# A change to a kernel

A Trainium2 kernel in Tile for eight cores. Each change is traced through the code before it is run; then its result is given, and at the end why.

## The inputs

From the reference program:

~~~python
D_MODEL = 1024
BATCH = 1
SEQ = 256
DEPTH = 2
N_A_LAYERS = DEPTH // 2
N_B_LAYERS = DEPTH - N_A_LAYERS
EPS = 1e-6
GLA_HEADS = 4
GLA_QK_TOT = D_MODEL // 2
GLA_V_TOT = D_MODEL
GLA_DK = GLA_QK_TOT // GLA_HEADS
GLA_DV = GLA_V_TOT // GLA_HEADS
GLA_GATE_RANK = 16
GLA_TAU = 16.0
GLA_CHUNK = 64
GLA_SPLITS = [GLA_QK_TOT, 2 * GLA_QK_TOT, 2 * GLA_QK_TOT + GLA_V_TOT, 2 * GLA_QK_TOT + 2 * GLA_V_TOT]
GLA_IN_TOT = 2 * GLA_QK_TOT + 2 * GLA_V_TOT + GLA_GATE_RANK
FOX_HD = 64
FOX_HEADS = D_MODEL // FOX_HD
FOX_BLOCK = 128
KV_SPLITS = [D_MODEL, 2 * D_MODEL]
KV_TOT = 2 * D_MODEL + FOX_HEADS
PEER_HEADS = 8
PEER_KEYS = 128
PEER_N = PEER_KEYS * PEER_KEYS
PEER_TOPK = 16
PEER_DHALF = 128
PEER_DQ = 2 * PEER_DHALF
PEER_CHUNK = 128
kernel_name = "yoco_gla_fox_peer_hybrid"
_drawn_inputs = setup_float32
def setup_float32(seed: int = 0) -> dict:
    key = jax.random.key(0)
    ks = jax.random.split(key, 20)
    f32 = jnp.float32
    D = D_MODEL
    nrm = lambda k, shp, sc: jax.random.normal(k, shp, f32) * sc
    return {
        'x': nrm(ks[0], (BATCH, SEQ, D), 1.0),
        'norm_mix': 1.0 + nrm(ks[1], (DEPTH, D), 0.02),
        'norm_ffn': 1.0 + nrm(ks[2], (DEPTH, D), 0.02),
        'gla_w_in': nrm(ks[3], (N_A_LAYERS, D, GLA_IN_TOT), D ** -0.5),
        'gla_w_g2': nrm(ks[4], (N_A_LAYERS, GLA_GATE_RANK, GLA_QK_TOT), GLA_GATE_RANK ** -0.5),
        'gla_b_g': nrm(ks[5], (N_A_LAYERS, GLA_QK_TOT), 0.5),
        'gla_norm_o': 1.0 + nrm(ks[6], (N_A_LAYERS, GLA_V_TOT), 0.02),
        'gla_w_o': nrm(ks[7], (N_A_LAYERS, GLA_V_TOT, D), 0.5 * GLA_V_TOT ** -0.5),
        'kv_norm': 1.0 + nrm(ks[8], (D,), 0.02),
        'kv_w': nrm(ks[9], (D, KV_TOT), D ** -0.5),
        'fox_b_f': jax.random.uniform(ks[10], (FOX_HEADS,), f32, 1.0, 4.0),
        'fox_w_q': nrm(ks[11], (N_B_LAYERS, D, D), D ** -0.5),
        'fox_w_o': nrm(ks[12], (N_B_LAYERS, D, D), 0.5 * D ** -0.5),
        'peer_w_q': nrm(ks[13], (DEPTH, D, PEER_HEADS * PEER_DQ), D ** -0.5),
        'peer_sub_keys': nrm(ks[14], (DEPTH, PEER_HEADS, 2, PEER_KEYS, PEER_DHALF), PEER_DHALF ** -0.5),
        'peer_u': nrm(ks[15], (DEPTH, PEER_N, D), D ** -0.5),
        'peer_v': nrm(ks[16], (DEPTH, PEER_N, D), PEER_HEADS ** -0.5),
        'norm_final': 1.0 + nrm(ks[17], (D,), 0.02),
    }
def setup_float32(seed=0):
    import zlib
    import numpy as np
    out = dict(_drawn_inputs(seed))
    spreads = {}
    factors = {'kv_norm': 4.488, 'norm_final': 2.874}
    for name, (base, spread) in spreads.items():
        noise = np.random.default_rng([zlib.crc32(name.encode()), seed]).standard_normal(out[name].shape)
        drawn = base * np.exp(spread * noise) if base else spread * noise
        out[name] = __import__('jax').numpy.asarray(drawn.astype(out[name].dtype))
    for name, factor in factors.items():
        out[name] = (out[name] * factor).astype(out[name].dtype)
    return out
def setup_inputs():
    return {k: jnp.asarray(v).astype(jnp.bfloat16) for k, v in setup_float32(0).items()}
~~~

## The kernel

This version passes the check below. Parts that the changes do not touch are left out, as marked.

~~~python
from contextlib import ExitStack
from concourse import mybir
import concourse.bass as bass
BF = mybir.dt.bfloat16
F32 = mybir.dt.float32
HF = mybir.dt.float16
I32 = mybir.dt.int32
ALU = mybir.AluOpType
AF = mybir.ActivationFunctionType
AX = mybir.AxisListType
GROUP = [list(range(8))]
SP = ("core_a", "core_b", "hbm")
HEAD = ("core_a", "core_b")
EPS = 1e-6
LOGEXP = "natural_log_exp_and_others"
GELU = "gelu_and_others"
FLIGHT = 3 << 18
def input_shard_spec():
    return {
        "peer_u": (None, SP, None),
        "peer_v": (None, SP, None),
        "peer_w_q": (None, None, SP),
        "peer_sub_keys": (None, SP, None, None, None),
        "gla_w_g2": (None, None, HEAD),
        "gla_b_g": (None, HEAD),
        "gla_norm_o": (None, SP),
        "fox_w_q": (None, None, SP),
        "fox_b_f": (SP,),
    }
SWITCH = 6.0
FILL, WARM_FROM = 0.9, 1.0
EXPN = ((0, 0), (1, 0))
SAME = {"DVE": 0.14, "ACT": 0.1}
PE_COL, PE_TICK, PE_BUSY = 0.00052, 3.413, 3060
LOOK = 0.5
class Op:
    def __init__(self, eng, cost, run, reads, writes, seq, table=None):
        self.eng, self.cost, self.run, self.seq, self.table = eng, cost, run, seq, table
        self.reads, self.writes = reads, writes
        self.deps, self.succs, self.gates = set(), set(), []
        self.extra = 0.0
        self.result = None
        self.alts = None
        self.xfer, self.paced, self.size = 0.0, False, 0
        self.out, self.fill = None, 0
def region(ap):
    t, dims = ap.tensor, [list(d) for d in ap.ap]
    size = mybir.dt.size(ap.dtype)
    pitch = dims[0][0]
    if pitch <= 0:
        return (t.name, 0, 1 << 30, 0, 128)
    lo = (ap.offset % pitch) * size
    span = sum((n - 1) * st for st, n in dims[1:] if st > 0)
    p0 = ap.offset // pitch
    return (t.name, lo, lo + (span + 1) * size, p0, p0 + dims[0][1])
def overlap(a, b):
    return a[1] < b[2] and b[1] < a[2] and a[3] < b[4] and b[3] < a[4]
class Recorder:
    ENGINES = {"tensor": "PE", "vector": "DVE", "scalar": "ACT", "gpsimd": "Pool", "sync": "SP"}
    LAT = 0.2
    def __init__(self, tc):
        self.tc, self.real, self.ops, self.open = tc, tc.nc, [], None
        self.tiles = {}
        for attr, name in self.ENGINES.items():
            setattr(self, attr, Proxy(self, attr, name))
    def tile(self, t, tag, bufs):
        self.tiles[t.name] = (tag, bufs)
        return t
    def add(self, eng, cost, run, reads, writes, table=None, extra=0.0, gates=()):
        op = Op(eng, cost, run, reads, writes, len(self.ops), table)
        op.extra, op.gates = extra, list(gates)
        if self.open is not None:
            self.open.append(op)
        else:
            self.ops.append(op)
        return op
    def group(self):
        return Group(self)
    def after(self, op, *earlier):
        op.gates += [e for e in earlier if e is not None]
    def either(self, make):
        keep, self.open = self.open, []
        make("DVE")
        make("ACT")
        (a, b), self.open = self.open, keep
        op = self.add("DVE", a.cost, a.run, a.reads, a.writes)
        op.alts = {"DVE": (a.cost, a.run), "ACT": (b.cost, b.run)}
        return op
# ... lines 89 to 106 left out
    def schedule(self):
        self.link()
        users = {}
        for op in self.ops:
            for acc in op.reads + op.writes:
                if acc[0] in self.tiles:
                    users.setdefault(acc[0], set()).add(op)
        left = {t: len(u) for t, u in users.items()}
        free, held = {}, set()
# ... lines 116 to 118 left out
        tiles_of = {op: sorted({a[0] for a in op.reads + op.writes if a[0] in users}) for op in self.ops}
        engines = ["PE", "DVE", "ACT", "Pool", "SP"]
        clock = dict.fromkeys(engines, 0.0)
        waiting = {op: len(op.deps) for op in self.ops}
        avail = {e: [] for e in engines}
        sp = [op for op in self.ops if op.eng == "SP"]
        for op in self.ops:
            op.ready = 0.0
            if not waiting[op] and op.eng != "SP":
                for e in op.alts or (op.eng,):
                    avail[e].append(op)
        order, table, spi = [], "E", 0
        columns, flying, wire, fresh = {}, [], 0.0, {}
        def start_of(op):
            at = op.ready
            need = {}
            for t in tiles_of[op]:
                if t not in held:
                    need.setdefault(self.tiles[t][0], []).append(t)
            for tag, ts in need.items():
                if len(free[tag]) < len(ts):
                    return None
                at = max(at, sorted(free[tag])[len(ts) - 1])
            return at
        while len(order) < len(self.ops):
            best = None
            for e in engines:
                if e == "SP":
                    cand = [sp[spi]] if spi < len(sp) and not waiting[sp[spi]] else []
                else:
                    cand = avail[e]
                live = [(max(clock[e], st), op) for op in cand for st in [start_of(op)] if st is not None]
                if not live:
                    continue
                t0 = min(st for st, _ in live)
                worth = lambda op: op.prio - (SWITCH if op.table and op.table != table else 0.0)
                st, pick = max(((st, op) for st, op in live if st <= t0 + 1e-9), key=lambda x: (worth(x[1]), -x[1].seq))
                for st2, op in live:
                    if st2 < st + LOOK * pick.cost and worth(op) > worth(pick) + 1.0:
                        st, pick = st2, op
                        break
                if best is None or st < best[0]:
                    best = (st, pick, e)
            assert best is not None, "no schedule: " + str([(op.eng, op.seq) for e in engines for op in avail[e]][:20])
            st, op, eng = best
            if op.eng == "SP":
                spi += 1
            else:
                for e in op.alts or (op.eng,):
                    avail[e].remove(op)
                if op.alts:
                    op.eng = eng
                    op.cost, op.run = op.alts[eng]
            if op.table and op.table != table:
                st = max(st, clock["ACT"] + 1.3)
                table = op.table
                op.load = table
# ... lines 176 to 178 left out
            for t in tiles_of[op]:
                if t not in held:
                    fresh[t] = sorted(free[self.tiles[t][0]])[0]
            if op.eng == "PE":
                cols = cost / PE_COL
                op.fill = 0
                idle = max(clock["PE"], fresh.get(op.writes[0][0], 1e9)) + 0.1
                if st - idle > 0.12 and idle > WARM_FROM and self.fillable(op):
                    op.fill = int(FILL * min(st - idle, 7.0) / 0.107)
                    for i in range(op.fill):
                        at = int((idle + 0.107 * i / FILL + 8.6) / PE_TICK)
                        columns[at] = columns.get(at, 0) + 128
                tick = int((st + 8.6) / PE_TICK)
                if columns.get(tick - 1, 0) < PE_BUSY:
                    cost = cols * 0.000833
                columns[tick] = columns.get(tick, 0) + cols
            if op.paced:
                ahead = 0
                for at, n in reversed(flying):
                    ahead += n
                    if ahead >= FLIGHT:
                        st = max(st, at)
                        break
            if op.eng != "PE":
                for t in tiles_of[op]:
                    fresh[t] = 1e9
            end = st + cost
            clock[op.eng] = end
            op.start = st
            done = end + op.extra
            if op.xfer:
                wire = max(wire, end + 0.65) + op.xfer
                done = wire + 0.9
                flying.append((done, op.size))
            order.append(op)
            for t in tiles_of[op]:
                if t not in held:
                    held.add(t)
                    pool = free[self.tiles[t][0]]
                    pool.sort()
# ... lines 219 to 221 left out
                if not left[t]:
                    free[self.tiles[t][0]].append(max(x.done for x in users[t]) + self.LAT)
            op.done = done
            for x in op.succs:
                x.ready = max(x.ready, done + (self.LAT if x.eng != op.eng else SAME.get(op.eng, 0.07)))
                waiting[x] -= 1
                if not waiting[x] and x.eng != "SP":
                    for e in x.alts or (x.eng,):
                        avail[e].append(x)
        order.sort(key=lambda op: (op.start, op.seq))
        return order
    @staticmethod
    def fillable(op):
        out = op.out
        if out is None or len(out.shape) != 2 or out.shape[0] != 128 or out.shape[1] < 128:
            return False
        return True
    def keep_warm(self, op):
        if not op.fill:
            return
        out = op.out[:, 0:128]
        for _ in range(op.fill):
            if out.dtype == F32:
                self.real.tensor.matmul(out, lhsT=self.warm[HF], rhs=self.warm[HF], start=True, stop=True)
            else:
                self.real.tensor.transpose(out, self.warm[out.dtype], self.warm[out.dtype])
    def issue(self):
        E = mybir.EngineType
        order = self.schedule()
        with self.tc.manual_schedule(engines={E.PE, E.Activation, E.DVE, E.Pool, E.SP}):
            for op in order:
                if op.load:
                    self.real.scalar.preload_act_table_set(LOGEXP if op.load == "E" else GELU)
                self.keep_warm(op)
                op.result = op.run()
class Group:
    def __init__(self, rec):
        self.rec = rec
    def __enter__(self):
        self.rec.open = []
        return self
    def __exit__(self, *exc):
        parts, self.rec.open = self.rec.open, None
        reads = sum((p.reads for p in parts), [])
        writes = sum((p.writes for p in parts), [])
        self.op = self.rec.add(parts[0].eng, sum(p.cost for p in parts), lambda: [p.run() for p in parts][-1], reads, writes)
        self.op.out = parts[0].out
class Proxy:
    def __init__(self, rec, attr, name):
        self.rec, self.attr, self.name = rec, attr, name
    def __getattr__(self, method):
        eng = getattr(self.rec.real, self.attr)
        def call(*args, **kw):
            out = kw["out"] if "out" in kw else args[0]
            outs = [out] + ([kw["accum_out"]] if kw.get("accum_out") is not None else [])
            ins = [a for a in list(args) + list(kw.values()) if isinstance(a, bass.AP) and not any(a is o for o in outs)]
            func = next((a for a in args if isinstance(a, AF)), None)
            table = "E" if func in (AF.Exp, AF.Ln) else "G" if func in (AF.Gelu, AF.Tanh) else None
            op = self.rec.add(self.name, cost_of(self.name, method, out, ins), lambda: getattr(eng, method)(*args, **kw), [region(a) for a in ins], [region(o) for o in outs], table)
            op.out = out
            return op
        return call
def cost_of(eng, method, out, ins):
    n = 1
    for st, k in list(out.ap)[1:]:
        n *= k
    wide = [a for a in ins if any(st and k > 1 for st, k in list(a.ap)[1:])]
    n = max([n] + [int(a.free_size()) for a in wide]) if method in ("max", "match_replace", "tensor_reduce") else n
    half = all(mybir.dt.size(a.dtype) == 2 for a in [out] + wide) and not any(in_psum(a) for a in [out] + wide)
    if eng == "PE":
        four = 7 if mybir.dt.size(ins[0].dtype) == 4 else 1
        return max(0.03, n * PE_COL * four)
    if eng == "ACT":
        return 0.1 + n * (0.00076 if any(in_psum(a) for a in wide) else 0.0009)
    if eng == "Pool":
        return 0.5 if n == 1 else 0.08 + 0.0014 * n
    if method in ("tensor_scalar", "tensor_copy") and n > 128 and mybir.dt.size(out.dtype) == 2 and all(mybir.dt.size(a.dtype) == 2 for a in wide):
        return 0.12 + n * 0.00053
    if method == "reciprocal":
        return 0.07 + 0.006 * n
    if method == "transpose" and eng == "DVE":
        return 0.06 + 0.00105 * n
    if method == "tensor_tensor_scan":
        return 0.07 + 0.0021 * n
    return 0.06 + n * (0.00053 if half and n > 128 else 0.00105)
def in_psum(ap):
    return "PS" in str(ap.space)
class Kernel:
    def __init__(self, tc, ins, out, ctx):
        self.tc, self.nc, self.ins, self.out = tc, Recorder(tc), ins, out
        self.cst = ctx.enter_context(tc.sbuf_pool(name="cst", bufs=1))
        self.wts = ctx.enter_context(tc.sbuf_pool(name="wts", bufs=1))
        self.act = ctx.enter_context(tc.sbuf_pool(name="act", bufs=1))
        self.ps = ctx.enter_context(tc.psum_pool(name="ps", bufs=1))
        self.bulk, self.gate, self.paced, self.pe_last, self.block, self.before_v, self.stall = [], None, False, None, {}, [], 0.0
        self.res, self.ht, self.w, self.gr, self.bs, self.rb, self.rc, self.rx, self.og, self.hnp = [{} for _ in range(10)]
    def bank(self, name):
        return self.nc.tile(self.ps.tile([128, 512], F32, name=name, tag="bank", bufs=6), "bank", 6)
    def tbank(self, name, dt=HF):
        return self.nc.tile(self.ps.tile([128, 1024], dt, name=name, tag="tbank", bufs=2), "tbank", 2)
    def sb(self, shape, dt, name, tag=None, bufs=None):
        return self.nc.tile(self.act.tile(shape, dt, name=name, tag=tag or name, bufs=bufs), tag or name, bufs or 1)
    def t5(self, name, shape=None, dt=F32):
        return self.sb(shape or [128, 128], dt, name, tag="t5", bufs=15)
    def copy(self, dst, src, scale=None):
        def make(eng):
            if eng == "ACT":
                self.nc.scalar.activation(dst, src, AF.Copy, **({} if scale is None else {"scale": scale}))
            elif scale is None:
                self.nc.vector.tensor_copy(dst, src)
            else:
                self.nc.vector.tensor_scalar(dst, src, scale, None, ALU.mult)
        return self.nc.either(make)
    def open_block(self):
        out, blk = {}, {}
        for hf in range(2):
            for kind in ("a0", "a1", "a2"):
                out[0, kind, hf] = self.sb([128, 8, 128], HF, f"x{kind}{hf}")
            out[1, "a2", hf] = self.sb([128, 8, 65], F32, f"xfa{hf}")
            out[0, "rx", hf] = self.sb([128, 3, 16], HF, f"xrx{hf}")
            out[0, "gr", hf] = self.sb([128, 8, 16, 16], HF, f"xgr{hf}")
        out[0, "vr", 0] = self.sb([128, 8, 128], HF, "xvr0")
        out[0, "vr", 1] = self.sb([128, 8, 64], HF, "xvr1")
        out[0, "vs", 1] = self.sb([128, 8, 64], HF, "xvs1")
        outs = [t[:] for t in out.values()]
        kinds = sorted({k[1:] for k in out})
        blk["out"] = {(layer, *k): out.get((layer, *k), out[0, *k]) for k in kinds for layer in range(2)}
        blk["slot"] = {k: i for i, k in enumerate(blk["out"])}
        def run():
            blk["cm"] = self.tc.collective(replica_groups=GROUP, shared_outs=outs, sems=len(blk["slot"]))
            blk["cc"] = blk["cm"].__enter__()
        blk["open"] = self.nc.add("Pool", 0.3, run, [], [region(o) for o in outs], extra=1.5)
        blk["sent"], blk["left"] = {}, len(blk["slot"])
        self.block = blk
    def exchange(self, kind, hf, in_, **kw):
# ... lines 357 to 359 left out
        def run():
            cc = blk["cc"]
            sem = cc.sems[blk["slot"][*kind, hf]]
            inc = cc.remote_dma_broadcast_einops(out[:], in_, remote_sem=sem, **kw)
            cc.wait_inc(sem, inc, acquire=[out[:]])
            blk["left"] -= 1
            if not blk["left"]:
                blk["cm"].__exit__(None, None, None)
        src = region(in_)
        op = self.nc.add("Pool", 0.2, run, [src], [region(out[:])], extra=1.2 + 0.75 * (src[2] - src[1]) * (8 if "repeat" in kw else 1) / 2048)
        self.nc.after(op, blk["open"])
        if hf:
            self.nc.after(op, blk["sent"].get((kind, 0)))
        blk["sent"][kind, hf] = op
        return out
    def gather(self, kind, src, hf):
        return self.exchange(kind, hf, src, repeat="R p f -> S p R f")
    def setup(self):
        nc, cst = self.nc, self.cst
        g = nc.gpsimd
        self.ident = cst.tile([128, 128], BF, name="ident")
        g.memset(self.ident[:], 1.0)
        g.affine_select(out=self.ident[:], in_=self.ident[:], pattern=[[-1, 128]], compare_op=ALU.is_equal, fill=0.0, base=0, channel_multiplier=1)
        self.ident16 = cst.tile([128, 128], HF, name="ident16")
        nc.vector.tensor_copy(self.ident16[:], self.ident[:])
        nc.warm = {BF: self.ident[:], HF: self.ident16[:]}
        self.identf = cst.tile([128, 128], F32, name="identf")
        nc.vector.tensor_copy(self.identf[:], self.ident[:])
        self.ones16 = cst.tile([128, 128], HF, name="ones16")
        nc.vector.memset(self.ones16[:], 1.0)
        self.onesbb = cst.tile([128, 128], BF, name="onesbb")
        nc.vector.memset(self.onesbb[:], 1.0 / 1024)
        self.onesb = self.onesbb[:, 0:1]
        self.onesf = cst.tile([128, 128], F32, name="onesf")
        nc.vector.memset(self.onesf[:], 1.0)
        self.mhalf = cst.tile([128, 1], F32, name="mhalf")
        nc.vector.memset(self.mhalf[:], -0.5)
        self.eps = cst.tile([128, 1], F32, name="eps")
        nc.vector.memset(self.eps[:], EPS)
        self.m01 = cst.tile([128, 128], BF, name="m01")
        g.memset(self.m01[:], 1.0)
        g.affine_select(out=self.m01[:], in_=self.m01[:], pattern=[[1, 128]], compare_op=ALU.is_ge, fill=0.0, base=0, channel_multiplier=-1)
        self.mneg = cst.tile([128, 128], BF, name="mneg")
        g.memset(self.mneg[:], 0.0)
        g.affine_select(out=self.mneg[:], in_=self.mneg[:], pattern=[[-1, 128]], compare_op=ALU.is_ge, fill=-1e30, base=0, channel_multiplier=1)
        self.iota_i = cst.tile([128, 256], I32, name="iota_i")
        g.iota(self.iota_i[:], pattern=[[0, 2], [1, 128]], base=0, channel_multiplier=0)
        self.iota_b = cst.tile([128, 128, 8], HF, name="iota_b")
        g.iota(self.iota_b[:], pattern=[[1, 128], [0, 8]], base=0, channel_multiplier=0, allow_small_or_imprecise_dtypes=True)
        self.sel = cst.tile([2, 2, 128], BF, name="sel")
        g.memset(self.sel[:], -1.0)
        g.affine_select(out=self.sel[:], in_=self.sel[:], pattern=[[-1, 2], [0, 128]], compare_op=ALU.is_equal, fill=0.0, base=0, channel_multiplier=1)
    def load(self, shape, src, name, pool=None, eng=None, tag=None, bufs=None, slow=False):
        pool = pool or self.wts
        t = self.nc.tile(pool.tile(shape, BF, name=name, tag=tag or name, bufs=bufs), tag or name, bufs or 1)
        self.dma(t[:], src, slow)
        return t
    def dma(self, dst, src, slow=False):
        r = region(dst)
        size = (r[2] - r[1]) * (r[4] - r[3])
        gates, self.gate = ([self.gate] if self.gate is not None else []), None
        paced = self.paced
        def run():
            inst = self.nc.real.sync.dma_start(out=dst, in_=src)
            info = mybir.DependencyInfo(mybir.DependencyClass.Sync, mybir.DependencyReason.DATA)
            for g in gates:
                self.tc.add_manual_dep(inst.ins, g.result.ins.name, info, reason="gate")
            ahead = 0
            for other, n in reversed(self.bulk if paced else []):
                ahead += n
                if ahead >= FLIGHT:
                    self.tc.add_manual_dep(inst.ins, other.ins.name, info, reason="pace")
                    break
            self.bulk.append((inst, size))
            return inst
        op = self.nc.add("SP", 0.37 + self.stall, run, [], [r], extra=2.0, gates=gates)
        self.stall = 0.0
        op.xfer = size / (145e3 if slow == 2 else 180e3 if slow else 330e3)
        op.paced, op.size = paced, size
    def kp(self, ap):
        return ap.rearrange("(k p) e -> p k e", p=128)
    def load_first(self):
        nc, ins = self.nc, self.ins
        xr = ins["x"][0].rearrange("(t p) d -> p t d", p=128)
        self.x = [self.load([128, 1024], xr[:, t, :], f"x{t}", pool=self.act, tag="big2", bufs=6) for t in range(2)]
        self.nr = [self.cst.tile([n, 128], BF, name=f"nrow{i}") for i, n in enumerate((8, 34))]
# ... lines 446 to 460 left out
        self.wv = self.nc.tile(self.wts.tile([128, 8, 2, 128], BF, name="wv", tag="wpq"), "wpq", 1)
# ... lines 462 to 464 left out
        self.u, self.v, self.wpq, self.sk, self.kt, self.wq16 = {}, {}, {}, {}, {}, {}
# ... lines 466 to 473 left out
        self.xsp = self.act.tile([128, 2, 4, 32], BF, name="xsp")
# ... lines 475 to 477 left out
    def load_wo(self, layer):
        wo = self.nc.tile(self.wts.tile([128, 8, 128], BF, name=f"wop{layer}", tag=("wr", "wo0")[layer]), ("wr", "wo0")[layer], 1)
        src = self.kp(self.ins[("gla_w_o", "fox_w_o")[layer]][0])
        for b in range(4):
            self.dma(wo[:, :, 32 * b:32 * b + 32], src[:, :, bass.ds(self.pid * 32 + 256 * b, 32)], slow=2)
        return wo
    def load_rows(self, n, src, name, tag=None):
        w = self.nc.tile(self.wts.tile([128, 8, n], BF, name=name, tag=tag or name), tag or name, 1)
        for b in range(4):
            self.dma(w[32 * b:32 * b + 32], src.rearrange("(b k j) e -> b j k e", b=4, j=32)[b], slow=n < 256)
        return w
    def load_second(self):
        nc, ins, pid = self.nc, self.ins, self.pid
# ... lines 491 to 498 left out
        bf = self.cst.tile([2, 1], BF, name="bf")
        self.dma(bf[:], ins["fox_b_f"].rearrange("(e o) -> e o", o=1))
        self.bff = self.cst.tile([2, 1], F32, name="bff")
        nc.vector.tensor_copy(self.bff[:], bf[:])
        self.wo[1] = self.load_wo(1)
        self.gfin = self.cst.tile([128, 4, 32], BF, name="gfin")
        self.dma(self.gfin[:].unsqueeze(2), ins["norm_final"][:].partition_broadcast(128).rearrange("p (b s j) -> p b s j", b=4, j=32)[:, :, bass.ds(pid, 1), :])
        self.load_u1(range(5, 8))
    def load_u(self, layer, which):
        u = self.ins["peer_u"][layer].rearrange("(i p) d -> p i d", p=128)
        self.u[layer] += [self.load([128, 1024], u[:, i, :], f"u{layer}_{i}", tag="uv", bufs=16) for i in which]
    def load_u1(self, which):
        src = self.ins["peer_u"][1].rearrange("(q a i) (b c) -> q b i a c", q=8, i=32, b=4)
        for q in which:
            x = self.nc.tile(self.wts.tile([128, 8, 256], BF, name=f"u1_{q}", tag="uq", bufs=5), "uq", 5)
            for b in range(4):
                self.dma(x[32 * b:32 * b + 32], src[q, b])
            self.u[1].append(x)
    def load_v(self, layer):
        v = self.ins["peer_v"][layer].rearrange("(i p) d -> p i d", p=128)
        self.v[layer] = [self.load([128, 1024], v[:, i, :], f"v{layer}_{i}", tag="uv", bufs=16) for i in range(16)]
    def load_route(self, layer):
        if layer:
            self.wpq[layer] = self.load_rows(256, self.ins["peer_w_q"][layer], f"wpq{layer}", tag="wpq")
        else:
            self.wpq[layer] = self.load([128, 8, 256], self.kp(self.ins["peer_w_q"][layer]), f"wpq{layer}", tag="wpq")
        self.sk[layer] = self.load([128, 2, 128], self.ins["peer_sub_keys"][layer, 0].rearrange("c n d -> n c d"), f"sk{layer}", tag="sk", bufs=2)
    def prep_norms(self):
        self.nv = self.cst.tile([128, 42], BF, name="nv")
        self.nvf = self.cst.tile([128, 42], F32, name="nvf")
        for i, (lo, n) in enumerate(((0, 8), (8, 34))):
            tb = self.nc.tile(self.ps.tile([128, 1024], BF, name=f"tnv{i}", tag="bank", bufs=6), "bank", 6)
            self.nc.tensor.transpose(tb[:, 0:n], self.nr[i][:], self.ident[0:n, 0:n])
            self.nc.vector.tensor_copy(self.nv[:, lo:lo + n], tb[:, 0:n])
            self.nc.vector.tensor_copy(self.nvf[:, lo:lo + n], tb[:, 0:n])
    def fold(self, w, gi):
        n = w.shape[2]
        out = w[:].bitcast(HF)
        self.nc.gpsimd.tensor_tensor(out, w[:], self.nv[:, gi:gi + 8].unsqueeze(2).to_broadcast([128, 8, n]), ALU.mult)
        return out
    def prep_u(self, layer):
        nc = self.nc
        ut = self.nc.tile(self.wts.tile([128, 8, 2048], BF, name=f"ut{layer}", tag="ut"), "ut", 1)
# ... lines 542 to 558 left out
    def fold16(self, w, gi):
        out = w[:].bitcast(HF)
        for k in range(8):
            self.copy(out[:, k, :], w[:, k, :], self.nvf[:, gi + k:gi + k + 1])
        return out
    def prep_keys(self, layer):
        nc = self.nc
        tb = self.tbank(f"tk{layer}", BF)
        for c in range(2):
            nc.tensor.transpose(tb[:, 128 * c:128 * c + 128], self.sk[layer][:, c, :], self.ident[:])
        kt = self.sb([128, 2, 128], BF, f"kt{layer}", tag="kt", bufs=2)
        self.copy(kt[:].rearrange("p c n -> p (c n)"), tb[:, 0:256])
        self.kt[layer] = kt
    def proj(self, ps, w, h):
        with self.nc.group():
            for k in range(8):
                self.nc.tensor.matmul(ps, lhsT=w(k), rhs=h[:, k, :], start=k == 0, stop=k == 7)
    def squares(self, ht, name):
        sq = self.sb([128, 8, 128], BF, "sq" + name, tag="big2", bufs=6)
        for k in range(0, 8, 4):
            a, b = sq[:, k:k + 4, :], ht[:, k:k + 4, :]
            self.nc.either(lambda e: self.nc.scalar.activation(a, b, AF.Square) if e == "ACT" else self.nc.vector.tensor_tensor(a, b, b, ALU.mult))
        return sq
    def stats_exp(self, ht, name, key, dt=F32, also=None):
        nc = self.nc
        sq = self.squares(ht, name)
        pn = self.bank("pn" + name)
        if also is not None:
            self.proj(pn[0:also.shape[2], 256:384], lambda k: also[:, k, :], ht)
        with nc.group():
          for k in range(8):
            nc.tensor.matmul(pn[:, 0:128], lhsT=self.onesbb[:], rhs=sq[:, k, :], start=k == 0, stop=k == 7)
        with nc.group():
          for k in range(8):
            nc.tensor.matmul(pn[:, 128:129], lhsT=sq[:, k, :], rhs=self.onesbb[:, 0:1], start=k == 0, stop=k == 7)
        rb = self.sb([128, 128], dt, "rb" + name, tag=f"rbe{dt}", bufs=2)
        rc = self.sb([128, 1], F32, "rc" + name, tag="rc", bufs=4)
        ln = self.t5("ln" + name)
        for o, c in ((rb, slice(0, 128)), (rc, slice(128, 129))):
            l = ln[:] if o is rb else o[:]
            nc.scalar.activation(l, pn[:, c], AF.Ln, bias=self.eps[:])
            nc.scalar.activation(o[:], l, AF.Exp, scale=-0.5)
        self.rb[key], self.rc[key] = rb, rc
        return pn
    def stats(self, ht, name, key):
        nc = self.nc
        sq = self.squares(ht, name)
        pn = self.bank("pn" + name)
        with nc.group():
          for k in range(8):
            nc.tensor.matmul(pn[:, 128:129], lhsT=sq[:, k, :], rhs=self.onesb, start=k == 0, stop=k == 7)
        v = self.sb([128, 1], F32, "rv" + name, tag="rv", bufs=2)
        rc = self.sb([128, 1], F32, "rc" + name, tag="rc", bufs=4)
# ... lines 612 to 620 left out
    def input_norm(self):
# ... lines 622 to 626 left out
        for t in range(2):
# ... lines 628 to 634 left out
            junk = self.sb([128, 1024], BF, f"junk{t}", tag="big2", bufs=6)
            nc.scalar.activation(junk[:], self.x[t][:], AF.Square, scale=1.0 / 32, accum_out=ss[:, t:t + 1])
            nc.scalar.activation(rs[:, t:t + 1], ss[:, t:t + 1], AF.Ln, bias=self.eps[:])
            nc.scalar.activation(rs[:, t:t + 1], rs[:, t:t + 1], AF.Exp, scale=-0.5)
            dg = self.t5(f"dgx{t}")
            nc.vector.tensor_scalar(dg[:], self.identf[:], rs[:, t:t + 1], None, ALU.mult)
            pn = self.bank(f"pnx{t}")
            nc.tensor.matmul(pn[:, 0:128], lhsT=self.onesf[:], rhs=dg[:], start=True, stop=True)
            rb = self.t5(f"rbx{t}")
            self.copy(rb[:], pn[:, 0:128])
            self.rb[t] = rb
# ... lines 646 to 649 left out
    def input_res(self):
        nc = self.nc
        tb = self.tbank("txs", BF)
        for t in range(2):
            nc.tensor.transpose(tb[:, 128 * t:128 * t + 128], self.xsl[:, t, :], self.ident[:])
        for t in range(2):
            self.res[t] = self.sb([128, 128], F32, f"res0_{t}", tag="res", bufs=4)
            nc.vector.tensor_copy(self.res[t][:], tb[:, 128 * t:128 * t + 128])
    def gla(self, raw, hns):
        nc = self.nc
        V, S, PE = nc.vector, nc.scalar, nc.tensor
        R2 = range(2)
        bg, go = self.nvf[:, 40:41], self.nvf[:, 41:42]
        sc = 128.0 ** -0.5
        pz = [self.bank(f"pz{h}") for h in R2]
        pk = [self.bank(f"pk{h}") for h in R2]
        gl = [self.sb([16, 128], HF, f"gl{h}") for h in R2]
        az, mz, c, dm, em, ep, eo, kd, qd, xo, rm, sr = [[self.t5(f"{x}{h}") for h in R2] for x in ("az", "mz", "cum", "dm", "em", "ep", "eo", "kd", "qd", "xo", "rm", "sr")]
        vb = [self.sb([128, 256], HF, f"vb{h}") for h in R2]
        at = [self.sb([128, 2, 128], HF, f"at{h}") for h in R2]
        for h in R2:
            self.proj(pz[h][0:16, 256:384], lambda k: self.wl[:, k, :], raw[h])
            V.tensor_tensor(gl[h][:], pz[h][0:16, 256:384], self.rb[h][0:16, :], ALU.mult)
        for h in R2:
            PE.matmul(pz[h][:, 0:128], lhsT=self.wg2[:], rhs=gl[h][:], start=True, stop=True)
            V.tensor_scalar(mz[h][:], pz[h][:, 0:128], bg, 0.0, ALU.add, ALU.min)
            S.activation(az[h][:], pz[h][:, 0:128], AF.Abs, bias=bg)
            S.activation(az[h][:], az[h][:], AF.Exp, scale=-1.0)
            S.activation(az[h][:], az[h][:], AF.Ln, bias=1.0)
        for h in R2:
            self.proj(pk[h][:, 0:128], lambda k: self.wk[:, k, :], hns[h])
        for h in R2:
            self.proj(pk[h][:, 128:256], lambda k: self.wq[:, k, :], hns[h])
        for h in R2:
            V.tensor_tensor_scan(c[h][:], mz[h][:], az[h][:], 0.0, ALU.add, ALU.subtract)
            V.tensor_scalar(dm[h][:], c[h][:], c[h][:, 63:64], 640.0, ALU.subtract, ALU.min)
            V.tensor_scalar(dm[h][:], dm[h][:], -640.0, None, ALU.max)
            S.activation(em[h][:], dm[h][:], AF.Exp, scale=-1.0 / 16)
            S.activation(ep[h][:], dm[h][:], AF.Exp, scale=1.0 / 16)
            if h == 0:
                cb = self.sb([128, 1], F32, "cb")
                V.tensor_scalar(cb[:], c[0][:, 127:128], 1.0 / 16, None, ALU.mult)
                S.activation(eo[0][:], c[0][:], AF.Exp, scale=-1.0 / 16, bias=cb[:])
            else:
                S.activation(eo[1][:], c[1][:], AF.Exp, scale=1.0 / 16)
        for h in R2:
            with nc.group():
              for k in range(8):
                PE.matmul(pk[h][:, 256:512], lhsT=hns[h][:, k, :], rhs=self.wv[:, k, :, :].rearrange("p a b -> p (a b)"), start=k == 0, stop=k == 7)
        for h in R2:
            self.proj(pz[h][:, 128:256], lambda k: self.wr[:, k, :], hns[h])
        for h in R2:
            V.tensor_tensor(kd[h][:], pk[h][:, 0:128], em[h][:], ALU.mult)
            V.scalar_tensor_tensor(qd[h][:], pk[h][:, 128:256], sc, ep[h][:], ALU.mult, ALU.mult)
            if h == 0:
                V.tensor_tensor(xo[0][:], pk[0][:, 0:128], eo[0][:], ALU.mult)
            else:
                V.scalar_tensor_tensor(xo[1][:], pk[1][:, 128:256], sc, eo[1][:], ALU.mult, ALU.mult)
            S.activation(vb[h][:], pk[h][:, 256:512], AF.Copy)
        pt = self.bank("pt")
        PE.matmul(pt[:, 0:128], lhsT=kd[0][:], rhs=qd[0][:], start=True, stop=True)
        PE.matmul(pt[:, 128:256], lhsT=kd[1][:], rhs=qd[1][:], start=True, stop=True)
        PE.matmul(pt[:, 256:384], lhsT=xo[0][:], rhs=xo[1][:], start=True, stop=True)
        V.tensor_tensor(at[0][:, 0, :], pt[:, 0:128], self.m01[:], ALU.mult)
        V.tensor_tensor(at[1][:, 0, :], pt[:, 128:256], self.m01[:], ALU.mult)
        S.activation(at[1][:, 1, :], pt[:, 256:384], AF.Copy)
        for h in R2:
            V.tensor_scalar(rm[h][:], pz[h][:, 128:256], -40.0, None, ALU.max)
        po = [self.bank(f"po{h}") for h in R2]
        sq = [self.sb([128, 256], BF, f"sqo{h}") for h in R2]
        ro = [self.t5(f"ro{h}") for h in R2]
        for h in R2:
            for e in R2:
                o = po[h][:, 128 * e:128 * e + 128]
                with nc.group():
                    PE.matmul(o, lhsT=vb[h][:, 128 * e:128 * e + 128], rhs=at[h][:, 0, :], start=True, stop=h == 0)
                    if h:
                        PE.matmul(o, lhsT=vb[0][:, 128 * e:128 * e + 128], rhs=at[1][:, 1, :], start=False, stop=True)
            S.activation(sq[h][:], po[h][:, 0:256], AF.Square, scale=2.0)
            with nc.group():
              for e in R2:
                PE.matmul(po[h][:, 256:384], lhsT=self.onesbb[:], rhs=sq[h][:, 128 * e:128 * e + 128], start=e == 0, stop=e == 1)
            S.activation(rm[h][:], rm[h][:], AF.Exp, scale=-1.0)
            S.activation(rm[h][:], rm[h][:], AF.Ln, bias=1.0)
            S.activation(rm[h][:], rm[h][:], AF.Exp, scale=-1.0)
            V.scalar_tensor_tensor(sr[h][:], pz[h][:, 128:256], go, rm[h][:], ALU.mult, ALU.mult)
            S.activation(ro[h][:], po[h][:, 256:384], AF.Ln, bias=self.eps[:])
            S.activation(ro[h][:], ro[h][:], AF.Exp, scale=-0.5)
            V.tensor_tensor(sr[h][:], po[h][:, 0:128], sr[h][:], ALU.mult)
            ob = self.sb([128, 128], HF, f"ob{h}", tag="ob", bufs=4)
            V.tensor_tensor(ob[:], sr[h][:], ro[h][:], ALU.mult)
            self.og[h] = self.gather("a0", ob[:], h)
    def out_proj(self, og, layer, hf):
        pw = self.bank(f"pw{layer}{hf}")
        self.proj(pw[:, 0:128], lambda k: self.wo[layer][:, k, :], og)
        self.ht[hf] = self.add_residual(pw[:, 0:128], f"m{layer}{hf}", hf, keep=layer == 1)
    def residual0(self, hf):
        nc = self.nc
        pw = self.bank(f"pwp{hf}")
        self.proj(pw[:, 0:128], lambda k: self.wop[:, k, :], self.og[hf])
        self.before_v.append(nc.ops[-1])
        xt = self.tbank(f"txp{hf}", BF)
        nc.tensor.transpose(xt[:, 0:128], self.xsp[:, hf].rearrange("p b j -> p (b j)"), self.ident[:])
        xf = self.sb([128, 128], F32, f"xf{hf}", tag="xf")
        self.copy(xf[:], xt[:, 0:128])
        self.res[hf] = self.sb([128, 128], F32, f"resp{hf}", tag="res", bufs=4)
        nc.vector.tensor_tensor(self.res[hf][:], pw[:, 0:128], xf[:], ALU.add)
    def add_residual(self, ps, name, hf, keep=True):
        nc = self.nc
        res = self.sb([128, 128], F32, "res" + name, tag="res", bufs=4) if keep else None
        hb = self.sb([128, 128], HF, "hb" + name, tag="hb", bufs=3)
        self.last_hb = nc.vector.tensor_tensor(hb[:], ps, self.res[hf][:], ALU.add)
        if keep:
            nc.vector.tensor_tensor(res[:], ps, self.res[hf][:], ALU.add)
            self.res[hf] = res
        return self.gather("a1" if name[0] == "m" else "a2", hb[:], hf)
    def route(self, layer, hf, ht):
        nc = self.nc
        V, S = nc.vector, nc.scalar
        n = f"{layer}{hf}"
        T = lambda shape, dt, name: self.sb(shape, dt, name + n, tag="r" + name, bufs=2)
        pq = self.bank("pq" + n)
        qt = T([128, 2, 128], HF, "qt")
        for c in range(2):
            self.proj(pq[:, 128 * c:128 * c + 128], lambda k: self.wq16[layer][:, k, 128 * c:128 * c + 128], ht)
        self.copy(qt[:].rearrange("p a b -> p (a b)"), pq[:, 0:256])
        for c in range(2):
            nc.tensor.matmul(pq[:, 256 + 128 * c:384 + 128 * c], lhsT=qt[:, c, :], rhs=self.kt[layer][:, c, :], start=True, stop=True)
        sp = T([128, 2, 128], I32, "sp")
        V.scalar_tensor_tensor(sp[:].rearrange("p a b -> p (a b)"), pq[:, 256:512].bitcast(I32), -128, self.iota_i[:], ALU.bitwise_and, ALU.bitwise_or)
        spf = sp[:].bitcast(F32)
        st = T([128, 2, 16], F32, "st")
        sx = self.sb([128, 2, 128], F32, "sx" + n, tag="rsx", bufs=1)
        for c in range(2):
            V.max(st[:, c, 0:8], spf[:, c, :])
        for c in range(2):
            V.match_replace(sx[:, c, :], st[:, c, 0:8], spf[:, c, :], -3e38)
        for c in range(2):
            V.max(st[:, c, 8:16], sx[:, c, :])
        sti = st[:].bitcast(I32)
        ids = T([128, 2, 16], I32, "ids")
        m = T([128, 2], F32, "m")
        V.tensor_tensor(m[:, 0:1], st[:, 0, 0:1], st[:, 1, 0:1], ALU.add)
        V.tensor_scalar(ids[:, 0, :], sti[:, 0, :], 127, 7, ALU.bitwise_and, ALU.logical_shift_left)
        V.scalar_tensor_tensor(m[:, 1:2], m[:, 0:1], -1.0, m[:, 0:1], ALU.mult, ALU.max)
        V.tensor_scalar(ids[:, 1, :], sti[:, 1, :], 127, None, ALU.bitwise_and)
        V.tensor_scalar(m[:, 1:2], m[:, 1:2], 1e-18, 0.0625, ALU.max, ALU.mult)
        cs = T([128, 60], F32, "cs")
        ci = T([128, 60], I32, "ci")
        s1 = T([128, 16], F32, "s1")
        def pairs(o, a, b):
            yield o[:, 0:16], a[:, 0:1].to_broadcast([128, 16]), b
            yield o[:, 16:31], a[:, 1:16], b[:, 0:1].to_broadcast([128, 15])
            for lo, na, nb, at in ((1, 3, 7, 31), (4, 4, 2, 52)):
                yield o[:, at:at + na * nb].rearrange("p (a b) -> p a b", a=na), a[:, lo:lo + na].unsqueeze(2).to_broadcast([128, na, nb]), b[:, 1:1 + nb].unsqueeze(1).to_broadcast([128, na, nb])
        for o, a, b in pairs(ci, ids[:, 0, :], ids[:, 1, :]):
            V.tensor_tensor(o, a, b, ALU.bitwise_or)
        V.tensor_scalar(s1[:], st[:, 0, :], m[:, 0:1], m[:, 1:2], ALU.subtract, ALU.subtract)
        for o, a, b in pairs(cs, s1[:], st[:, 1, :]):
            V.tensor_tensor(o, a, b, ALU.add)
        cp = T([128, 60], I32, "cp")
        V.scalar_tensor_tensor(cp[:], cs[:].bitcast(I32), -16384, ci[:], ALU.bitwise_and, ALU.bitwise_or)
        cpf = cp[:].bitcast(F32)
        bs = T([128, 16], F32, "bs")
        cx = T([128, 60], F32, "cx")
        V.max(bs[:, 0:8], cpf)
        V.match_replace(cx[:], bs[:, 0:8], cpf, -3e38)
        V.max(bs[:, 8:16], cx[:])
        self.bs[hf] = bs
    def gates(self, layer, hf):
        nc = self.nc
        V, S = nc.vector, nc.scalar
        n = f"{layer}{hf}"
        T = lambda shape, dt, name: self.sb(shape, dt, name + n, tag="r" + name, bufs=2)
        bs, rc = self.bs[hf], self.rc[hf]
        dd = T([128, 16], F32, "dd")
        th = T([128, 16], F32, "th")
        V.tensor_scalar(dd[:], bs[:], bs[:, 0:1], rc[:], ALU.subtract, ALU.mult)
        S.activation(th[:], dd[:], AF.Tanh, scale=0.5)
        bsi = bs[:].bitcast(I32)
        rt = T([128, 3, 16], HF, "rt")
        ij = T([128, 2, 16], I32, "ij")
        V.tensor_scalar(ij[:, 0, :], bsi, 7, 127, ALU.logical_shift_right, ALU.bitwise_and)
        V.tensor_scalar(ij[:, 1, :], bsi, 127, None, ALU.bitwise_and)
        V.tensor_copy(rt[:, 0:2, :], ij[:])
        ge = T([128, 16], F32, "ge")
        z = T([128, 1], F32, "z")
        V.tensor_scalar(dd[:], th[:], -1.0, 1.0, ALU.mult, ALU.add)
        V.reciprocal(dd[:], dd[:])
        V.scalar_tensor_tensor(ge[:], th[:], 1.0, dd[:], ALU.add, ALU.mult, accum_out=z[:])
        V.reciprocal(z[:], z[:])
        V.tensor_scalar(rt[:, 2, :], ge[:], z[:], None, ALU.mult)
# ... lines 842 to 846 left out
    def gate_matrix(self, layer, hf):
        nc = self.nc
        V, S = nc.vector, nc.scalar
# ... lines 850 to 869 left out
    def normed(self, layer, hf):
        self.hnp[hf] = self.sb([128, 8, 128], HF, f"hnp{layer}{hf}", tag="hnp", bufs=2)
        hg = self.sb([128, 8, 128], HF, f"hg{layer}{hf}", tag="big2", bufs=6)
        g = self.nv[:, 16 + 8 * layer:24 + 8 * layer]
        self.nc.gpsimd.tensor_tensor(hg[:], self.ht[hf][:], g.unsqueeze(2).to_broadcast([128, 8, 128]), ALU.mult)
        self.nc.vector.tensor_tensor(self.hnp[hf][:], hg[:], self.rb[hf][:].unsqueeze(1).to_broadcast([128, 8, 128]), ALU.mult)
# ... lines 876 to 888 left out
    def experts_out(self, layer, hf):
# ... lines 890 to 892 left out
        for q in range(4):
            wv = w[:, 4 * q:4 * q + 4, :].rearrange("p i (r t) -> p r i t", r=8)
            nc.vector.tensor_tensor(wv, wv, gr[:, :, 4 * q:4 * q + 4, :], ALU.mult)
        po = [self.bank(f"pvo{layer}{hf}_{b}") for b in range(2)]
        vo = self.sb([128, 1024], HF, f"vo{layer}{hf}", tag="big2", bufs=6)
        slices = lambda p: p[:].rearrange("p (b s j) -> p s b j", b=2, j=32)
        pr = self.bank(f"prs{layer}{hf}")
        def expert(i, b, cols):
            nc.tensor.matmul(po[b][:], lhsT=w[:, i, :], rhs=cols(self.v[layer][i]), start=i == 0, stop=i == 15)
        def chain(op):
            nc.after(op, self.pe_last, *self.before_v)
            self.before_v = []
            self.pe_last = op
        def total(vr, o, last):
            with nc.group():
                for r in range(8):
                    if layer == 0:
                        nc.tensor.matmul(o, lhsT=vr[:, r, :], rhs=self.ident16[:], start=r == 0, stop=r == 7)
                    else:
                        nc.tensor.matmul(o, lhsT=self.ident16[:], rhs=vr[:, r, :], start=r == 0, stop=False)
                if layer:
                    nc.tensor.matmul(o, lhsT=self.res[hf][:], rhs=self.identf[:, last], start=False, stop=True)
        if hf == 0:
# ... lines 916 to 920 left out
            for b in range(2):
                self.copy(vo[:].rearrange("p (s c b j) -> p c s b j", c=2, b=2, j=32)[:, b], slices(po[b]))
            vr = self.exchange("vr", hf, vo[:].rearrange("p (s f) -> p s f", f=128), rearrange="R p S f -> S p R f")
            total(vr, pr[:, 0:128], slice(0, 128))
        else:
            for b in range(2):
# ... lines 927 to 932 left out
                for h in range(2):
                    s = slice(4 * h, 4 * h + 4)
                    self.copy(part.rearrange("p (s b j) -> p s b j", b=2, j=32)[:, s], slices(po[b])[:, s])
                vr = self.exchange(("vr", "vs")[b], hf, part.rearrange("p (s f) -> p s f", f=64), rearrange="R p S f -> S p R f")
                sl = slice(64 * b, 64 * b + 64)
# ... lines 938 to 940 left out
        else:
            ft = self.sb([128, 65], F32, f"ft{hf}", tag="ft", bufs=2)
            nc.vector.tensor_tensor(ft[:, 0:64].bitcast(HF), pr[:, 0:128], self.gfin[:].rearrange("p b j -> p (b j)"), ALU.mult)
            junk = self.sb([128, 128], BF, f"jf{hf}", tag="jf", bufs=2)
            nc.scalar.activation(junk[:], pr[:, 0:128], AF.Square, scale=1.0 / 32, accum_out=ft[:, 64:65])
            self.ht[hf] = self.gather("a2", ft[:], hf)
    def fox(self, hf, ht):
        nc = self.nc
        V, S = nc.vector, nc.scalar
# ... lines 950 to 955 left out
        with nc.group():
          for k in range(8):
            nc.tensor.matmul(pf[:, 256:384], lhsT=ht[:, k, :], rhs=self.fv[:, k, :], start=k == 0, stop=k == 7)
        z, az, mz = [self.t5(x + n, [2, 128]) for x in ("fz", "faz", "fmz")]
        V.tensor_tensor(z[:], pz[0:2, 256:384], rb[0:2, :], ALU.mult)
        S.activation(az[:], z[:], AF.Abs, bias=self.bff[:])
        V.tensor_scalar(mz[:], z[:], self.bff[:], 0.0, ALU.add, ALU.min)
        S.activation(az[:], az[:], AF.Exp, scale=-1.0)
        S.activation(az[:], az[:], AF.Ln, bias=1.0)
        if hf == 0:
# ... lines 966 to 970 left out
        sl = slice(128 * hf, 128 * hf + 128)
        V.tensor_tensor_scan(c[:, sl], mz[:], az[:], c[:, 127:128] if hf else 0.0, ALU.add, ALU.subtract)
        cs = self.fcs
        V.tensor_copy(cs[:, 0, sl], c[:, sl])
        V.tensor_tensor(cs[:, 1, sl], c[:, sl], cs[:, 0, sl], ALU.subtract)
        qb = self.sb([128, 128], HF, "fqb" + n, tag="fqb", bufs=2)
        V.tensor_tensor(kb[:, sl], pf[:, 0:128], rb, ALU.mult)
        V.scalar_tensor_tensor(qb[:], pf[:, 128:256], 0.125, rb, ALU.mult, ALU.mult)
        S.activation(vb[:, hf, :], pf[:, 256:384], AF.Copy, scale=rc)
        nk = 128 * (hf + 1)
        mx = self.sb([128, 2], F32, "fmx" + n, tag="fmx", bufs=2)
# ... lines 982 to 990 left out
        for h in range(2):
            V.tensor_reduce(mx[:, h:h + 1], s[h], axis=AX.X, op=ALU.max, negate=True)
        p = self.sb([128, 2, nk], HF, "fp" + n)
        sm = self.sb([128, 2], F32, "fsm" + n, tag="fsm", bufs=2)
# ... lines 995 to 1003 left out
        V.tensor_copy(pT[:].rearrange("p a b -> p (a b)"), tb[:, 0:2 * nk])
        po = self.bank("fpo" + n)
        for h in range(2):
            with nc.group():
              for b in range(hf + 1):
                nc.tensor.matmul(po[64 * h:64 * h + 64, 0:128], lhsT=vb[:, b, 64 * h:64 * h + 64], rhs=pT[:, h, 128 * b:128 * b + 128], start=b == 0, stop=b == hf)
        ob = self.sb([128, 128], HF, "fob" + n, tag="ob", bufs=4)
        V.tensor_copy(ob[:], po[:, 0:128])
        self.og[hf] = self.gather("a0", ob[:], hf)
    def store(self, dst, src):
        self.nc.add("SP", 0.4, lambda: self.nc.real.sync.dma_start(out=dst, in_=src), [region(src)], [], extra=2.0)
    def final(self, hf):
        nc = self.nc
# ... lines 1017 to 1085 left out
def kernel(tc, ins, outs):
    with ExitStack() as ctx:
        Kernel(tc, ins, outs[0], ctx).run()
~~~

## The check

Each version is built for the chip and then run in the instruction-level simulator with its race detector on. The run must end, and the outputs must be finite and agree with the reference within bounds. A version can fail by a data race, a semaphore race, a deadlock, NaN or inf, wrong values, a read of memory that it has not written, or a refusal by the build. The simulator fills memory that was never written with NaN and refuses most reads of bytes that still belong to an earlier tile. Tile gives a tile its slot at its first write; tiles of one tag take their slots in the order in which the code first writes them, while other ready work may be reordered; a deadlock over slots is found when the kernel is built.

## Change 1, to the kernel above

~~~diff
--- before.py
+++ after.py
@@ -322,7 +322,7 @@
     def sb(self, shape, dt, name, tag=None, bufs=None):
         return self.nc.tile(self.act.tile(shape, dt, name=name, tag=tag or name, bufs=bufs), tag or name, bufs or 1)
     def t5(self, name, shape=None, dt=F32):
-        return self.sb(shape or [128, 128], dt, name, tag="t5", bufs=15)
+        return self.sb(shape or [128, 128], dt, name, tag="t5", bufs=14)
     def copy(self, dst, src, scale=None):
         def make(eng):
             if eng == "ACT":
@@ -390,6 +390,8 @@
         self.onesbb = cst.tile([128, 128], BF, name="onesbb")
         nc.vector.memset(self.onesbb[:], 1.0 / 1024)
         self.onesb = self.onesbb[:, 0:1]
+        self.onesf = cst.tile([128, 128], F32, name="onesf")
+        nc.vector.memset(self.onesf[:], 1.0)
         self.onesf = cst.tile([128, 128], F32, name="onesf")
         nc.vector.memset(self.onesf[:], 1.0)
         self.mhalf = cst.tile([128, 1], F32, name="mhalf")
@@ -716,7 +718,7 @@
         for h in R2:
             V.tensor_scalar(rm[h][:], pz[h][:, 128:256], -40.0, None, ALU.max)
         po = [self.bank(f"po{h}") for h in R2]
-        sq = [self.sb([128, 256], BF, f"sqo{h}") for h in R2]
+        sq = [self.sb([128, 256], F32, f"sqo{h}") for h in R2]
         ro = [self.t5(f"ro{h}") for h in R2]
         for h in R2:
             for e in R2:
@@ -725,10 +727,10 @@
                     PE.matmul(o, lhsT=vb[h][:, 128 * e:128 * e + 128], rhs=at[h][:, 0, :], start=True, stop=h == 0)
                     if h:
                         PE.matmul(o, lhsT=vb[0][:, 128 * e:128 * e + 128], rhs=at[1][:, 1, :], start=False, stop=True)
-            S.activation(sq[h][:], po[h][:, 0:256], AF.Square, scale=2.0)
+            S.activation(sq[h][:], po[h][:, 0:256], AF.Square, scale=1.0 / 16)
             with nc.group():
               for e in R2:
-                PE.matmul(po[h][:, 256:384], lhsT=self.onesbb[:], rhs=sq[h][:, 128 * e:128 * e + 128], start=e == 0, stop=e == 1)
+                PE.matmul(po[h][:, 256:384], lhsT=self.onesf[:], rhs=sq[h][:, 128 * e:128 * e + 128], start=e == 0, stop=e == 1)
             S.activation(rm[h][:], rm[h][:], AF.Exp, scale=-1.0)
             S.activation(rm[h][:], rm[h][:], AF.Ln, bias=1.0)
             S.activation(rm[h][:], rm[h][:], AF.Exp, scale=-1.0)
~~~

### Trace

1. The diff, in order.
 - `t5`: tag "t5" goes from 15 to 14 slots of 128 x 4 = 512 bytes per partition.
 - `setup`: a second `self.onesf = cst.tile([128, 128], F32, name="onesf")` with its memset, in pool `cst` (bufs=1).
 - `gla`: `sqo0` and `sqo1` go from BF to F32, 512 to 1024 bytes each.
 - `gla`: the Square scale goes from 2.0 to 1/16.
 - `gla`: the summing matmul takes `self.onesf` for `self.onesbb` as lhsT, still into `po[h][:, 256:384]`.

2. Are the values the same? Before, (2x)² = 4x² times 1/1024 gave x²/256. After, (x/16)² = x²/256 times 1.0. Two groups of 128 features make 256 = GLA_DV, so the result is still the mean square. `ro` then takes `Ln` with `bias=self.eps[:]` and `Exp` with -0.5, unchanged. The bf16 rounding of the squares goes away.

3. Is the matmul legal? Both operands are now F32, [128,128] against [128,128], output F32. `input_norm` has the same pairing: `lhsT=self.onesf[:], rhs=dg[:]`, where `dg` is an F32 t5 tile. The Square writes SBUF from PSUM on ScalarE, any dtype. The output is 128 columns of one bank.

4. Does the accumulation survive? Per h, the two o groups in `po[h]` close (columns 0:128, 128:256) before Square reads them. Then e=0 starts and e=1 adds in columns 256:384. By the Trainium skill's PSUM page a first matmul clears bits of the whole bank and quadrants, not data; the finished sums remain readable, and no group stays open. Flags and order are unaltered.

5. Can 14 t5 slots jam the recorder's schedule or Tile's slots? `gla` names 12 x 2 tiles plus two `ro`, but slots are taken at first write.
 - Start: `rbx0`, `rbx1` and a transient `dgx`; `rb` is read to form `gl`.
 - az and mz for both h: 4 more. The scan writes `c` and its end frees az, mz.
 - Per h then: c, dm, em, ep, eo, at most 5, so 10. If rm and sr of both h have run early, 4 more make 14. At that point em, ep, eo exist, so c and dm are finished (`cb` is its own tag) and 4 slots return.
 - kd, qd, xo each take a slot and then free em, ep, eo. From 6 + 4 = 10 the transient excess fits.
 - Last: kd, qd, xo pairs 6, rm, sr 4, ro 2 = 12.
 The printed chain therefore makes progress with 14; `start_of` returning None only delays an op. Readers of `rb` in left-out lines may hold two slots longer, but they come before hns, and rm needs hns through `pz[h][:, 128:256]`, so they do not add to the 14.

6. Does the doubled `onesf` hurt? The second tile rebinds `self.onesf`, so all later reads use the second, which its own memset fills. The first tile has one accessor, its memset. If both share tag "onesf" with one slot, the second write needs the first tile's release, which follows that memset alone.

7. Could the schedule place the second memset before the first? That would give the slot to the live tile and leave the dead memset waiting for the release after the `gla` matmuls, a DVE cycle. Both accesses are recorded through `region`, whose key is `t.name`, and both are given name "onesf" with the same bytes and partitions; with equal keys the write-after-write overlap would order them by sequence. `link` and the priority are left out, and whether the builder renames a repeated name is not printed. This stays a possible risk, not an established fault.

8. Is there space? t5 gives back 512, sqo takes 2 x 512 = 1024, and a separate second `onesf` would take 512. Net growth is 512 to 1024 bytes per partition. The total cannot be formed from the printed lines, and the growth is small.

9. Engine neighbours: the added memset is on DVE, like the rest. No wait is removed; Square to matmul to `Ln` are linked by tile accesses.

10. Weighing: the arithmetic is identical, the operands are legal and 14 slots carry the chain. The riskiest new access is the second memset of "onesf", closed as far as shown by the first tile having no reader and by the shared name in `region`. A deadlock over that slot is the main alternative. The forecast is a pass.

Verdict before the run: it passes the check (chance of passing: 68 in 100).

### Result

The version deadlocked.

~~~text
concourse.bass_interp.DeadlockException: Deadlock detected!
Tile onesf_146 (needed by I-587, InstMemset from kernel.py::280) is waiting for a slot of tag 'onesf' (without tag= or offset=, a tile's tag is its name) of pool 'cst' (bufs=1); all of that tag's slots are held by onesf_147.
Tile wpq0_129 (needed by I-775, InstDMACopy from kernel.py::425) is waiting for a slot of tag 'wpq' of pool 'wts' (bufs=1); all of that tag's slots are held by wv_117.
If the tiles on a line above must be live at the same time, raise bufs= for their tag or give some of them another tag.
Core 0, ins I-622, InstTensorCopy from kernel.py::280 deadlocked waiting for instruction I-587, InstMemset from kernel.py::280 to start in instruction I-622
Core 0, ins I-623, InstTensorCopy from kernel.py::280 deadlocked waiting for instruction I-622, InstTensorCopy from kernel.py::280 to start in instruction I-623
Core 0, ins I-636, InstMatmult from kernel.py::280 deadlocked waiting for instruction I-627
~~~

## Trying a fix

Step 7 named this fault. The message shows distinct names, onesf_146 and onesf_147, so `region` links nothing between the two memsets. The added tile pair lets onesf_147 take the only slot of 'onesf'; I-587 waits for it, I-622 waits behind I-587. One `self.onesf` tile suffices.

~~~diff
--- before.py
+++ after.py
@@ -393,6 +393,4 @@
         self.onesf = cst.tile([128, 128], F32, name="onesf")
         nc.vector.memset(self.onesf[:], 1.0)
-        self.onesf = cst.tile([128, 128], F32, name="onesf")
-        nc.vector.memset(self.onesf[:], 1.0)
         self.mhalf = cst.tile([128, 1], F32, name="mhalf")
         nc.vector.memset(self.mhalf[:], -0.5)
~~~

With one onesf tile and one memset, no second tile can compete for the slot, and every reader still finds 1.0. The F32 squares, the 1/16 scale and 14 t5 slots stay. Dropping one DVE op shifts the recorder's order slightly, so a t5 shortage that the first deadlock hid is the main risk; sqo adds 1024 bytes against 512 returned by t5. The slot chain of step 5 fits, so a pass is likely. Chance of passing: 87 in 100.

The patched version passed the check.

The pass confirms that one `onesf` tile cures the fault, and that 14 t5 slots, the F32 squares and the 1/16 scale hold together; the patched version was not run on a chip. No single hunk was tested alone. No overlap is given up, only the redundant second tile of the change. The shortage that the forecast feared did not appear, and the printed lines show no other doubled tile to mend.

## Why change 1 failed

Two tiles of one tag that has one slot, as here in pool `cst` with `bufs=1`, need the first tile's use to end before the second is written, so no use of the first may wait for that write or for work queued behind it in the order in which the instructions are issued. Tile gives the slot at the first write, and `issue` sets that order by `op.start`.

Nothing in the recorder kept the two memsets in source order: `cst.tile` bypasses `nc.tile`, so `free` and `held` do not model the slot. Before the change a single tile under the tag needed no such edge. The message shows `onesf_147`, the live tile, holding the slot while the memset of `onesf_146` waits on the DVE queue. The readers of `onesf_147`, such as the summing matmul in `gla`, need DVE results that stand behind that memset, so the release never comes. The message's `wpq` line is a consequence: `wv_117` keeps its slot until the `gla` matmuls have read it, and the patched version passed with that tag unchanged. The choice between the memsets likely fell to `op.prio`, set in lines left out.

On a chip. The build stops while the instructions are being ordered, so no program exists and nothing reaches a chip.

The trace in hindsight. Step 7 asked the right question and left it as a possible risk; step 10 then counted it as "closed as far as shown". That leaned on both tiles keeping the name "onesf", although step 7 had admitted that renaming was unsettled.

The printed code gave reason for doubt: `worth(x[1]), -x[1].seq` uses program order only to break ties. If `op.prio` grows with the work that waits on an op, a memset with no reader loses. Step 6 judged only the order in the source.

Step 9 did not ask what stands behind the dead memset on its in-order DVE queue: it looked for a wait removed, and the edit added one. Its "like the rest" is also wrong, since `ident`, `m01`, `mneg` and `sel` are set through `g`, on Pool. Step 10 named the deadlock, yet forecast a pass.

Step 5's "only delays an op" is too strong as a rule: `assert best is not None` stops the build when nothing can start. Its outcome stands, since the patched version keeps 14 slots and passed. Step 8's separate 512 bytes do not arise, since the two tiles share one slot.

To carry over. When an edit creates a second tile under a one-slot tag in a kernel that reorders its own instructions, check that something the scheduler records keeps the first tile's writes and reads ahead of the second tile's first write, or give the tiles separate slots. Otherwise a dead tile's write can be put after the live one and wait for its readers.
